# A change to a kernel

A Trainium2 kernel in raw Bass. Each change is traced through the code before it is run; then its result is given, and at the end why.

## The inputs

From the reference program:

~~~python
D_MODEL = 1024
BATCH = 1
SEQ = 256
DEPTH = 2
CHUNK = 64
QBLK = 128
A_HEADS = 4
A_DQK = 64
A_DV = 2 * A_DQK
B_HEADS = 4
B_DH = 128
C_HEADS = 4
C_DK = 128
C_DV = 256
ROPE_BASE = 10000.0
N_BRANCH = 3
D_FF = 2816
CONV_W = 3
LN_EPS = 1e-5
ALPHA = (2 * DEPTH) ** 0.25
BETA = (8 * DEPTH) ** -0.25
SPLITS = (A_HEADS * 2 * A_DQK, A_HEADS * 2 * A_DQK, A_HEADS * A_DV,
          B_HEADS * B_DH, B_HEADS * B_DH, B_HEADS * B_DH, B_HEADS,
          C_HEADS * C_DK, C_HEADS * C_DK, C_HEADS * C_DV, C_HEADS * C_DV,
          N_BRANCH * D_MODEL)
D_IN = int(sum(SPLITS))
SPLIT_IDX = tuple(int(v) for v in np.cumsum(SPLITS)[:-1])
N_MIXERS = 2
N_EVEN = (DEPTH + 1) // 2
N_ODD = DEPTH // 2
ALPHA_2 = (2.0 * DEPTH) ** 0.25
BETA_INIT = (8.0 * DEPTH) ** -0.25
GDN_K_HEADS = 4
GDN_V_HEADS = 8
GDN_HEAD_K = 128
GDN_HEAD_V = 128
GDN_KDIM = GDN_K_HEADS * GDN_HEAD_K
GDN_VDIM = GDN_V_HEADS * GDN_HEAD_V
GDN_CONV = 4
GDN_CHUNK = 64
GDN_QKV = 2 * GDN_KDIM + GDN_VDIM
def setup_inputs(seed=0):
    out = dict(first_inputs(seed))
    for name, value in second_inputs(seed + 1).items():
        if name != "x":
            out[name + "_2"] = value
    return out
def setup_inputs(seed=0):
    import zlib
    import numpy as np
    out = dict(_drawn_inputs(seed))
    spreads = {}
    factors = {'b_in': 4.112,
     'lam_q1': 43.81,
     'lam_k1': 5.207,
     'lam_q2': 8.0,
     'lam_k2': 5.32,
     'g_diff': 8.0,
     'g_ret': 8.0,
     'b_conv': 8.0,
     'a_norm_w_2': 18.332,
     'b_b_in_2': 5.057,
     'b_sinks_2': 8.0,
     'rel_bias_2': 3.052}
    for name, (base, spread) in spreads.items():
        noise = np.random.default_rng([zlib.crc32(name.encode()), seed]).standard_normal(out[name].shape)
        drawn = base * np.exp(spread * noise) if base else spread * noise
        out[name] = __import__('jax').numpy.asarray(drawn.astype(out[name].dtype))
    for name, factor in factors.items():
        out[name] = (out[name] * factor).astype(out[name].dtype)
    return out
~~~

## The kernel

This version passes the check below. Parts that the changes do not touch are left out, as marked.

~~~python
from contextlib import ExitStack
import math
import numpy as np
import concourse.bass as bass
from concourse import mybir
ALU = mybir.AluOpType
ACT = mybir.ActivationFunctionType
F32 = mybir.dt.float32
F32R = mybir.dt.float32r
AX = mybir.AxisListType.X
P = 128
S = 256
NT = S // P
# ... lines 14 to 27 left out
WQ_HEADS, WKV_HEADS, WD = 16, 2, 64
WINDOW = 128
BUCKETS, MAX_DIST = 32, 128
# ... lines 31 to 44 left out
def _layer_loads(l):
# ... lines 46 to 49 left out
    loads += [("bf", 0, 0)] + _halves("C", 6) + _halves("gate", 6)
# ... lines 51 to 59 left out
W_LOADS = {
    "start": [],
    **{p: _layer_loads(l) for l, p in enumerate(LAYERS)},
# ... lines 63 to 72 left out
RING_START = {part: sum(len(RING_LOADS[p]) for p in list(RING_LOADS)[:n]) for n, part in enumerate(RING_LOADS)}
LN_ROWS = ["g0", "b0", "g1", "b1"]
def _layer_rows(l):
# ... lines 76 to 82 stand in the diff
    "start": [],
    **{p: _layer_rows(l) for l, p in enumerate(LAYERS)},
    "middle": [("lnc", 0), ("gconv", 0), ("gpar", 0)] + [("ln1", r) for r in LN_ROWS]
    + [("relb", 0), ("hot", 0), ("tmask", 0), ("bkv", 0), ("bq", 0)] + [("ln2", r) for r in LN_ROWS]
# ... lines 87 to 89 left out
PER_PARTITION = {"adac", "nextc", "lnc", "conv", "gconv", "relb", "hot"}
HALF = 2048
W_WIDTH = {"bf": 32, "ba": 128, "router": 64}
W_SLOTS, R_SLOTS, BANKS = 4, 4, 8
# ... lines 94 to 97 left out
GIVEN = {
# ... lines 99 to 123 left out
    'gate_done': {'layer0': 4, 'layer1': 4},
# ... lines 125 to 192 left out
    return np.ascontiguousarray(np.concatenate([t[n] for n in CONST], 1).astype(np.float32))
def bias_tables():
    dist = 255 - np.arange(384)
    d = np.clip(dist, 0, None)
    exact = BUCKETS // 2
    df = np.maximum(d, 1).astype(np.float32)
    large = exact + (np.log(df / np.float32(exact)) / np.float32(math.log(MAX_DIST / exact))
                     * np.float32(BUCKETS - exact)).astype(np.int32)
    bucket = np.where(d < exact, d, np.minimum(large, BUCKETS - 1))
    ok = (dist >= 0) & (dist < WINDOW)
    hot = np.zeros((P, 512), np.float32)
    hot[:BUCKETS, :384] = (np.arange(BUCKETS)[:, None] == bucket[None, :]) & ok[None, :]
    mask = np.zeros(512, np.float32)
    mask[:384] = np.where(ok, 0.0, NEG)
    return hot, mask
# ... lines 208 to 224 left out
    def nth(self, at, k):
        return self.sem, at.value(self.per, k)
# ... lines 227 to 229 left out
    def __init__(self, n, filled, freed, unit, order, count, start=None):
        self.n, self.filled, self.freed, self.unit = n, filled, freed, unit
        self.order, self.count, self.start = order, count, start or {}
# ... lines 233 to 236 left out
        slot = (i + self.start.get(at.part, 0)) % self.n
        return slot, i // self.n, self.users(slot)
    def slot(self, at, name):
        return self.place(at, name)[0]
    def vacant(self, at, name):
        slot, before, per = self.place(at, name)
# ... lines 243 to 245 left out
    def full(self, at, name):
        slot, before, per = self.place(at, name)
        v = at.value(per, before + 1)
        return self.filled[slot], v * self.unit
# ... lines 250 to 252 left out
    def frees(self, at, name):
        return self.freed[self.slot(at, name)], 1
    def vacated(self, at, name):
        slot, before, per = self.place(at, name)
        return self.freed[slot], at.value(per, before + 2)
# ... lines 258 to 264 left out
    def slot(self, e, j):
        return (e * E_LOADS + j) % E_SLOTS if isinstance(e, int) else j % E_OVER
# ... lines 267 to 276 left out
    def frees(self, e, j):
        return self.freed[self.slot(e, j)], 1
    def vacated(self, e, j):
        return self.freed[self.slot(e, j)], self.turn(e, j, 2)
    def fills(self, e, j):
        return self.filled[self.slot(e, j)], 16
    def full(self, e, j):
        return self.filled[self.slot(e, j)], self.turn(e, j, 1) * 16
# ... lines 285 to 290 left out
        self.n, self.at = 0, None
    def count(self):
        self.n += 1
        return self.n
    def enter(self, part, turn=None):
        self.at, self.n = Pass(part, turn), 0
def program(nc, ins, out):
    ctx = ExitStack()
    with ctx:
# ... lines 300 to 317 left out
        R = sb("R", [P, R_SLOTS, 512])
# ... lines 319 to 345 left out
        spread = nc.dram_tensor("spread", (WQ_HEADS, P, 384), F32, kind="Internal").ap()
# ... lines 347 to 375 left out
        zCg = view(14352, NT, 1024)
# ... lines 377 to 381 left out
        yA, yB, yC = zA[:, :, 0:512], zB[:, :, 0:512], zCqk
        ada_slots = view(18448, 2, HALF)
        hTs = hT_high, hT_low
        yATs, yBTs = both(7680, 9224, 4, S), both(2048, 3072, 4, S)
# ... lines 386 to 408 left out
        relrow = view(5632, 384)
# ... lines 410 to 463 left out
        def expert_raw(e, j):
            slot = stream.slot(e, j)
            if slot > 6:
                return consts[:, spare] if slot == 7 else R[:, :, :].rearrange("p a b -> p (a b)")
# ... lines 468 to 504 left out
        rows = Ring(R_SLOTS, [sem(f"rows_in{i}") for i in range(R_SLOTS)],
                    [sem(f"rows_freed{i}") for i in range(R_SLOTS)], 16, R_LOADS,
                    {p: len(n) for p, n in R_LOADS.items()})
# ... lines 508 to 510 left out
        out_written, bias_out, bias_in = sem("out_written"), sem("bias_out"), sem("bias_in")
        pe_step, act_done, dve_done = sem("pe_step"), sem("act_done"), sem("dve_done")
# ... lines 513 to 532 left out
        gate_pre, gate_done = sig("gate_pre"), sig("gate_done")
# ... lines 534 to 551 left out
        def _(sp):
# ... lines 553 to 556 left out
            def load_row(at, name, src):
                sp.wait_ge(*rows.vacant(at, name))
                slot = rows.slot(at, name)
                sp.dma_start(R[:, slot, :], src).then_inc(*rows.fills(at, name))
            def row_source(at, name):
# ... lines 562 to 565 left out
                return ins["rows_" + at.part][n:n + 1, :].to_broadcast([P, 512])
            def load_all(at, after, inputs=None):
# ... lines 568 to 573 left out
                for n, name in enumerate(loads):
# ... lines 575 to 592 left out
            sp.dma_start(csil, ins["c_columns"]).then_inc(c_in, 16)
            sp.dma_start(consts[:, 0:2 * P], ins["constants"][:, 0:2 * P]).then_inc(consts_in, 16)
            for l in range(DEPTH):
# ... lines 596 to 602 stand in the diff
                    after["A", 0, 1] = [("adac", 0), ("lam", 0)]
                else:
                    after["ada", 0, 1], after["A", 0, 1] = [("adac", 0)], [("lam", 0)]
# ... lines 606 to 610 left out
            after = {("qkv", QKV[0], 0): [("lnc", 0), ("gconv", 0), ("gpar", 0)],
                     ("gout", 1, 1): [("ln1", r) for r in LN_ROWS],
                     ("up", 9, 0): [("relb", 0), ("hot", 0), ("tmask", 0)],
                     ("down", 10, 0): [("bkv", 0), ("bq", 0), ("ln2", "g0"), ("ln2", "b0")],
                     ("wq", 0, 1): [("ln2", "g1")],
# ... lines 616 to 648 left out
        def _(pool):
            for s in weights.freed + stream.freed + main_highs.freed + adas.freed + rows.freed + psum.freed:
                pool.sem_inc(s, 1)
            for p in LAYERS:
                at = Pass(p)
                for name in ADA_LOADS[p]:
# ... lines 655 to 657 left out
                        pool.wait_ge(*group_split.nth(at, 20))
                    pool.wait_ge(*adas.vacant(at, name))
                    n = W_LOADS[p].index(name)
# ... lines 661 to 668 stand in the diff
        @block.tensor
        def _(pe):
            mm, turn_over = nc.tensor.matmul, nc.tensor.transpose
# ... lines 672 to 680 left out
            def product(bank, lhs, rhs, start, stop):
                mm(bank, lhs[0], rhs[0], start=start, stop=False)
                mm(bank, lhs[0], rhs[1], start=False, stop=False)
                return mm(bank, lhs[1], rhs[0], start=False, stop=stop)
            def chunk(name, w, src, kt, width, after=None, by_token=False):
                halves = (kt * width + HALF - 1) // HALF
                each = kt // halves
                for half in range(halves):
# ... lines 689 to 715 left out
                    yield
# ... lines 717 to 856 left out
            def ada_row(c):
# ... lines 858 to 861 left out
                mm(bank[:, :], ones, acc_, start=True, stop=True).then_inc(*psum.fills(at, ("ada", c)))
# ... lines 863 to 1065 left out
            def cum_log(t):
                pe.wait_ge(*g_spread.nth(at, t + 1))
                for q in range(2):
                    pe.wait_ge(*psum.vacant(at, ("G", t, q)))
                    bank = banks[psum.slot(at, ("G", t, q))]
                    for i in range(4):
                        hh = 4 * q + i
                        mm(bank[:, i * P:(i + 1) * P], upto, gplus[t][:, hh, :], start=True, stop=False)
                        last = mm(bank[:, i * P:(i + 1) * P], gminus[t][:, hh, :], upto, start=False, stop=True)
                    last.then_inc(*psum.fills(at, ("G", t, q)))
            for n, i in enumerate(QKV):
# ... lines 1077 to 1082 left out
                if n == 3:
# ... lines 1084 to 1086 left out
                    mm(bank[:, 0:16], upto, decays, start=True, stop=True)
                    mm(bank[:, 16:32], ones, decays, start=True, stop=True).then_inc(*psum.fills(at, ("cum", 0)))
                if n == 4:
                    cum_log(0)
                if n == 5:
# ... lines 1092 to 1094 left out
                    for m in range(16):
                        f, t = (m % 4 + 4) if m < 8 else m % 4, m // 4 % 2
                        last = mm(bank[:, m:m + 1], gsq[:, f, toks[t]], ones[:, 0:1], start=True, stop=True)
# ... lines 1098 to 1130 left out
            def zs():
                for c in range(2):
                    yield from chunk(("z", c), ("z", c), hTs, KD, 512)
# ... lines 1134 to 1183 left out
            for q in range(2):
# ... lines 1185 to 1188 left out
                for i in range(4):
                    hh = 4 * q + i
                    mm(bank[:, i * P:(i + 1) * P], gtT[1][:, hh, :], gvb[:, 1, hh, :], start=True, stop=False)
                    last = mm(bank[:, i * P:(i + 1) * P], gaT[1][:, hh, :], gst[:, hh, :], start=False, stop=True)
# ... lines 1193 to 1230 left out
            hand_back()
            pe.wait_ge(*rows.full(at, ("relb", 0)))
            pe.wait_ge(*rows.full(at, ("hot", 0)))
# ... lines 1234 to 1240 stand in the diff
            run(chunk(("wkv", 0), ("wkv", 0), hTs, KD, 256, 12, True))
            run(chunk(("wq", 0), ("wq", 0), hTs, KD, 512))
            hand_back()
# ... lines 1244 to 1248 left out
            def late_queries():
                parts_ = [[v.rearrange("p (k n) -> p k n", k=4) for v in split_weights(("wq", 1, half))]
                          for half in range(2)]
                for c in range(2):
                    for t in range(NT):
# ... lines 1254 to 1265 left out
                        yield
# ... lines 1267 to 1273 left out
                    yield
            def output(kind, q, n):
                pe.wait_ge(*low_ready.nth(at, 2 * SPLIT[at.part].index((kind, n, 0)) + 2))
                parts_ = [v.rearrange("p (k n) -> p k n", k=4) for v in split_weights((kind, n, 0))]
                for t in range(NT):
# ... lines 1279 to 1290 left out
                    yield
            def woven():
                yield from late_queries()
                transposes("woT", wo, KD, y_ready, 4, 0, 1, quarters=(0,))
                yield
                for n in range(2):
                    yield from output("woa", 0, n)
# ... lines 1298 to 1333 left out
            mm(bank[:, 0:NE], upto, places[:, 0, :], start=True, stop=True)
            mm(bank[:, NE:2 * NE], ones, places[:, 0, :], start=True, stop=False)
            mm(bank[:, NE:2 * NE], upto, places[:, 1, :], start=False, stop=True)
            mm(bank[:, 2 * NE:3 * NE], ones, places[:, 0, :], start=True, stop=False)
            mm(bank[:, 2 * NE:3 * NE], ones, places[:, 1, :], start=False,
               stop=True).then_inc(*psum.fills(at, ("count", 0)))
            def gather(first=False, wide=1):
                pe.wait_ge(*select_ready.nth(at, 1))
                n = wide * P
                for q in range(2 * wide):
# ... lines 1344 to 1347 left out
                    for i in range(4 // wide):
                        f = (4 // wide * q + i) * P
                        for t in range(NT):
                            mm(bank[:, i * n:(i + 1) * n], xins[0][:, t, f:f + P], select[:, t, 0:n],
                               start=t == 0, stop=False)
                            last = mm(bank[:, i * n:(i + 1) * n], xins[1][:, t, f:f + P], select[:, t, 0:n],
# ... lines 1354 to 1361 left out
            def back(name):
                for half in range(2):
                    for t in range(NT):
                        pe.wait_ge(*psum.vacant(at, (name, t, half)))
                        bank = banks[psum.slot(at, (name, t, half))]
                        mm(bank[:, :], selectT[:, t, :], chosen_out[0][:, half, :], start=True, stop=False)
                        last = mm(bank[:, :], selectT[:, t, :], chosen_out[1][:, half, :], start=False, stop=True)
# ... lines 1369 to 1471 left out
        def _(act):
# ... lines 1473 to 1636 left out
            for l in range(DEPTH):
# ... lines 1638 to 1685 left out
                high_tiles("yA", 1, yATs)
                high(1)
                act.wait_ge(*gate_pre.nth(a.at, 1))
                do(zCg, zCg, ACT.Silu).then_inc(*gate_done.event(a.at))
                act.wait_ge(*gate_done.last(a.at))
                for n, g in enumerate((gA, gB, gC)):
                    act.wait_ge(*gate_pre.nth(a.at, 2 + n))
                    do(g[:, :, :], g[:, :, :], ACT.Sigmoid).then_inc(*gate_done.event(a.at))
                    act.wait_ge(*gate_done.last(a.at))
                    if n == 1:
                        high_tiles("yB", 1, yBTs)
# ... lines 1697 to 1699 left out
                high_tiles("yC", 2, yCTs)
# ... lines 1701 to 1722 left out
            conv = R[:, rows.slot(a.at, ("gconv", 0)), :]
# ... lines 1724 to 1960 left out
        def _(dve):
# ... lines 1962 to 1964 left out
            def add_row(job, r, dst, width=512, plus=None):
                dve.wait_ge(*psum.full(v.at, job))
                bank = banks[psum.slot(v.at, job)]
                if plus is None:
                    tt(dst, bank[:, 0:width], r[:, 0:width], ALU.add).then_inc(*psum.frees(v.at, job))
                    dve.wait_ge(*psum.vacated(v.at, job))
                else:
                    stt(dst, bank[:, 0:width], plus, r[:, 0:width], ALU.add, ALU.add).then_inc(*psum.frees(v.at, job))
# ... lines 1973 to 1979 left out
            def low(n):
                for _ in range(n):
                    lower_weight(v.at, next(state["split"]))
# ... lines 1983 to 2005 left out
            def low_tiles(name, n, dst, first=0):
                for q in range(first, n):
                    for t in range(NT):
                        job = (name, t, q)
                        state["group"] += 1
                        dve.wait_ge(*group_high.nth(v.at, state["group"]))
                        f, cols = slice(4 * q, 4 * q + 4), slice(t * P, (t + 1) * P)
                        hi = dst[0][:, f, cols].bitcast(F32)
                        dve.wait_ge(*psum.full(v.at, job))
                        bank = banks[psum.slot(v.at, job)]
                        tt(dst[1][:, f, cols], bank[:, :].rearrange("p (a i) -> p a i", a=4), hi,
                           ALU.subtract).then_inc(*psum.frees(v.at, job))
                        dve.wait_ge(*psum.vacated(v.at, job))
                        dve.nop().then_inc(*group_split.event(v.at))
# ... lines 2020 to 2086 left out
            def fold(g, b, sh, sc, to):
# ... lines 2088 to 2091 left out
                tt(modc[:, to + 8:to + 16], modc[:, to + 8:to + 16], modc[:, sh:sh + 8], ALU.add).then_inc(dve_done, 1)
                dve.wait_ge(dve_done, v.count())
            def ada_in(c):
# ... lines 2095 to 2104 left out
                if c == 0:
                    tt(m, bank[:, 4:8], m, ALU.add).then_inc(dve_done, 1)
# ... lines 2107 to 2125 left out
            def stat(t):
                V.bn_aggr(meanvar[:, t, :], stats[:, 2 * t:2 * t + 2, :]).then_inc(dve_done, 1)
                dve.wait_ge(dve_done, v.count())
                ts(inv[:, t:t + 1], meanvar[:, t, 1:2], EPS, None, ALU.add).then_inc(*var_ready.event(v.at))
# ... lines 2130 to 2147 left out
            def scale_x(at, name, n, signal=None):
# ... lines 2149 to 2153 left out
                tt(half, half, g.unsqueeze(1).to_broadcast([P, NT, 512]), ALU.mult).then_inc(*rows.frees(at, (name, f"g{n}")))
                dve.wait_ge(*rows.vacated(at, (name, f"g{n}")))
                tt(half, half, b.unsqueeze(1).to_broadcast([P, NT, 512]), ALU.add).then_inc(*rows.frees(at, (name, f"b{n}")))
# ... lines 2157 to 2159 left out
            def residual(jobs, gate, alpha, last=True):
                for job in jobs:
# ... lines 2162 to 2165 left out
                    if gate is None:
                        stt(dst, dst, alpha, bank[:, :], ALU.mult, ALU.add).then_inc(*psum.frees(v.at, job))
                        dve.wait_ge(*psum.vacated(v.at, job))
                    else:
                        tt(work[:, 0:512], bank[:, :], mod[:, gate + n, :], ALU.mult).then_inc(*psum.frees(v.at, job))
                        dve.wait_ge(*psum.vacated(v.at, job))
                        stt(dst, dst, alpha, work[:, 0:512], ALU.mult, ALU.add).then_inc(dve_done, 1)
# ... lines 2173 to 2184 left out
            def shifted_rows(name, scale, shift, between=lambda q: None, dst=hTs):
# ... lines 2186 to 2191 left out
                for q in range(2):
# ... lines 2193 to 2198 left out
                    for i in range(4):
                        f = 4 * q + i
                        o = ts(hT[:, f, P:S], bank[:, i * P:(i + 1) * P], scale[:, f:f + 1], shift[:, f:f + 1],
                               ALU.mult, ALU.add)
# ... lines 2203 to 2223 left out
            def hidden_conv(n, hid, taps, between):
                def gate(j):
# ... lines 2226 to 2236 left out
                for j in range(n):
# ... lines 2238 to 2241 left out
                    stt(c[:, 1:S], u[:, 0:S - 1], taps[:, n + j:n + j + 1], c[:, 1:S], ALU.mult, ALU.add).then_inc(dve_done, 1)
                    dve.wait_ge(dve_done, v.count())
                    stt(c[:, 2:S], u[:, 0:S - 2], taps[:, j:j + 1], c[:, 2:S], ALU.mult, ALU.add).then_inc(*hid_pre.event(v.at))
                    dve.wait_ge(*hid_pre.last(v.at))
                    if j:
                        gate(j - 1)
# ... lines 2248 to 2250 left out
                gate(n - 1)
                rest(n - 2)
                rest(n - 1)
            def mask(kind, h_, t, u, maps, scale, bias):
                K = (t + 1) * P
                b = u % 2
                for m in range(maps):
# ... lines 2258 to 2260 left out
                    stt(scores[:, b, m, 0:K], bank[:, 0:K], scale, bias(m, K), ALU.mult, ALU.add).then_inc(*psum.frees(v.at, job))
# ... lines 2262 to 2270 left out
            for l in range(DEPTH):
# ... lines 2272 to 2274 left out
                if not l:
# ... lines 2276 to 2278 left out
                    V.tensor_copy(modc[:, 0:64], R[:, rows.slot(v.at, ("adac", 0)), 0:64]
# ... lines 2280 to 2293 left out
                def lam_row():
                    dve.wait_ge(*rows.full(v.at, ("lam", 0)))
                    r = R[:, rows.slot(v.at, ("lam", 0)), :]
# ... lines 2297 to 2310 left out
                def take_chunk(kind, c, dst, signal):
                    dve.wait_ge(*rows.full(v.at, (kind, c)))
                    r = R[:, rows.slot(v.at, (kind, c)), :]
# ... lines 2314 to 2322 left out
                for n in range(6):
# ... lines 2324 to 2332 left out
                    if l and n == 0:
                        dve.wait_ge(*rows.full(v.at, ("adac", 0)))
                        V.tensor_copy(modc[:, 16:64], R[:, rows.slot(v.at, ("adac", 0)), 16:64]
# ... lines 2336 to 2342 left out
                r = R[:, rows.slot(v.at, ("bf", 0)), :]
                dve.wait_ge(*psum.full(v.at, ("bf", 0)))
                tt(logf[:, 0:8].rearrange("p (t h) -> p t h", t=NT),
                   banks[psum.slot(v.at, ("bf", 0))][:, 0:8].rearrange("p (t h) -> p t h", t=NT),
# ... lines 2347 to 2353 stand in the diff
                        r = R[:, rows.slot(v.at, (kind, c)), :]
                        for t in range(NT):
                            add_row((kind, c, t), r, dst(t))
# ... lines 2357 to 2359 left out
                        if kind == "gate" and c % 2:
                            dve.nop().then_inc(*gate_pre.event(v.at))
                    for c in range(6):
                        part = (zCqk, zCv, zCg)[c // 2]
                        one("C", c, lambda t: part[:, t, (c % 2) * 512:(c % 2 + 1) * 512])
                        yield
                    for c in range(6):
                        g = (gA, gB, gC)[c // 2]
                        one("gate", c, lambda t: g[:, t, (c % 2) * 512:(c % 2 + 1) * 512])
                        yield
                bg = background()
                def a_out(u):
# ... lines 2372 to 2374 left out
                    V.tensor_copy(yA[:, u % NT, (u // NT) * P:(u // NT + 1) * P], bank[:, 0:P]).then_inc(*psum.frees(v.at, job))
                    dve.wait_ge(*psum.vacated(v.at, job))
                def b_out(u):
# ... lines 2378 to 2381 left out
                    ts(yB[:, u % NT, hh * P:(hh + 1) * P], bank[:, 0:P],
# ... lines 2383 to 2386 left out
                def log_forget():
# ... lines 2388 to 2390 left out
                    yield
                    dve.wait_ge(*forget_exp.nth(v.at, 1))
                    ts(t8, t8, 1.0, None, ALU.add).then_inc(dve_done, 1)
                    dve.wait_ge(dve_done, v.count())
                    dve.nop().then_inc(*forget_pre.event(v.at))
                    yield
# ... lines 2397 to 2399 left out
                    yield
                forgets = log_forget()
                def spread_forget():
# ... lines 2403 to 2408 stand in the diff
                        if t == 0:
                            i.then_inc(dve_done, 1)
                            dve.wait_ge(dve_done, v.count())
# ... lines 2412 to 2417 stand in the diff
                    mask("A", u // NT, u % NT, u, 2, A_DQK ** -0.5, lambda m, K: blocks[:, 2 * P - K:2 * P])
# ... lines 2419 to 2424 stand in the diff
                    if u < 7:
                        mask_a(u + 1)
# ... lines 2427 to 2433 left out
                    stt(scores[:, b, 0, 0:K], scores[:, b, 0, 0:K], rsum[:, b, 0:1],
                                      scores[:, b, 1, 0:K], ALU.mult, ALU.add).then_inc(*probs.event(v.at))
# ... lines 2436 to 2444 left out
                    low(1)
                    if u in (2, 3, 4):
# ... lines 2447 to 2454 stand in the diff
                def sums_a():
                    for t in range(NT):
                        sq = work[:, 0:512]
                        tt(sq, yA[:, t, :], yA[:, t, :], ALU.mult).then_inc(dve_done, 1)
# ... lines 2459 to 2461 left out
                        if t == NT - 1:
                            ts(invs, invs, 1.0 / P, EPS, ALU.mult, ALU.add).then_inc(*var_ready.event(v.at))
                            dve.wait_ge(*var_ready.last(v.at))
                def scale_a():
                    std(8)
                    dve.wait_ge(*rows.full(v.at, ("gdiff", 0)))
                    g = R[:, rows.slot(v.at, ("gdiff", 0)), :]
                    for t in range(NT):
                        ya = yA[:, t, :].rearrange("p (h f) -> p h f", h=A_HEADS)
                        tt(ya, ya, invs[:, 4 * t:4 * t + 4].unsqueeze(2).to_broadcast([P, A_HEADS, P]), ALU.mult).then_inc(dve_done, 1)
                        dve.wait_ge(dve_done, v.count())
                        stt(yA[:, t, :], yA[:, t, :], lam[:, 3:4], g, ALU.mult, ALU.mult).then_inc(*y_ready.event(v.at))
                        dve.wait_ge(*y_ready.last(v.at))
                    dve.nop().then_inc(*rows.frees(v.at, ("gdiff", 0)))
                def rotate(t, s):
# ... lines 2477 to 2479 left out
                    cs = cos[:, t, :].unsqueeze(1).to_broadcast([P, C_HEADS, 64])
                    sn = sin[:, t, :].unsqueeze(1).to_broadcast([P, C_HEADS, 64])
# ... lines 2482 to 2491 left out
                    tt(t2, w[0], w[2], ALU.add).then_inc(dve_done, 1)
                    dve.wait_ge(dve_done, v.count())
                mask_b(8)
                for u in range(8, 16):
# ... lines 2496 to 2500 left out
                    dve.wait_ge(*probs.last(v.at))
                    if u % 2:
# ... lines 2503 to 2513 stand in the diff
                        dve.nop().then_inc(*zC_ready.event(v.at))
                b_out(15)
# ... lines 2516 to 2523 stand in the diff
                        bank = banks[psum.slot(v.at, job)]
                        n, o = S - j * P, j * S
# ... lines 2526 to 2530 left out
                    for t in range(NT):
# ... lines 2532 to 2535 left out
                        dve.wait_ge(dve_done, v.count())
                        V.bn_aggr(meanvar[:, 4 * t + h_, :], stats[:, 0, :]).then_inc(dve_done, 1)
# ... lines 2538 to 2573 stand in the diff
                        job = ("p", b_, n, t)
                        dve.wait_ge(*psum.full(v.at, job))
                        bank = banks[psum.slot(v.at, job)]
# ... lines 2577 to 2580 left out
                        else:
                            tt(work[:, 0:512], bank[:, :], g[:, t, cols], ALU.mult).then_inc(*psum.frees(v.at, job))
                            dve.wait_ge(*psum.vacated(v.at, job))
                            i = tt(mix[:, t, cols], mix[:, t, cols], work[:, 0:512], ALU.add)
# ... lines 2585 to 2587 left out
                            else:
                                i.then_inc(*signal.event(v.at))
                                dve.wait_ge(*signal.last(v.at))
# ... lines 2591 to 2596 stand in the diff
                gated(1, 0)
                low(1)
                gated(1, 1)
                low(1)
                dve.wait_ge(*gate_done.nth(v.at, 4))
                gated(2, 0, h_ready)
                low(1)
                low_tiles("mT", 1, mixTs)
                low(1)
                gated(2, 1, h_ready)
                low_tiles("mT", 2, mixTs, 1)
# ... lines 2608 to 2613 left out
                def keep_taps(q):
                    if q == 0:
                        dve.wait_ge(*rows.full(v.at, ("conv", 0)))
                        V.tensor_copy(taps_kept[:, :], R[:, rows.slot(v.at, ("conv", 0)), 0:88]
                                      ).then_inc(*rows.frees(v.at, ("conv", 0)))
                        dve.wait_ge(*rows.vacated(v.at, ("conv", 0)))
# ... lines 2620 to 2634 left out
                for c in range(FF1 // 256 - 2):
# ... lines 2636 to 2638 left out
                    if c == 0 and l + 1 < DEPTH:
                        dve.wait_ge(*rows.full(v.at, ("nextc", 0)))
                        V.tensor_copy(modc[:, 0:16], R[:, rows.slot(v.at, ("nextc", 0)), 0:16]
# ... lines 2642 to 2662 left out
            V.tensor_copy(modc[:, 0:48], R[:, rows.slot(v.at, ("lnc", 0)), 0:48]
# ... lines 2664 to 2666 left out
            par = R[:, rows.slot(v.at, ("gpar", 0)), :]
# ... lines 2668 to 2674 left out
            tt(d16, pairs_[:, :, 8:16], par[:, 8:16].unsqueeze(1).to_broadcast([P, NT, GV]), ALU.add
# ... lines 2676 to 2679 left out
            def spread8(col):
                return col.unsqueeze(2).to_broadcast([P, GV, P])
            def pairs8(t):
                return gkn[:, t, :, :].unsqueeze(2).to_broadcast([P, GK, 2, P])
# ... lines 2684 to 2688 left out
            eye = ident.unsqueeze(1).to_broadcast([P, GV, P])
# ... lines 2690 to 2692 left out
            def mask_decays(t):
                for q in range(2):
                    dve.wait_ge(*psum.full(v.at, ("G", t, q)))
                    bank = banks[psum.slot(v.at, ("G", t, q))]
                    tt(gdec[t][:, halves[q], :], bank[:, :].rearrange("p (a i) -> p a i", a=4),
                       causal[:, P:2 * P].unsqueeze(1).to_broadcast([P, 4, P]), ALU.add
                       ).then_inc(*psum.frees(v.at, ("G", t, q)))
            dve.wait_ge(*rows.full(v.at, ("gconv", 0)))
            taps = R[:, rows.slot(v.at, ("gconv", 0)), :]
            for n, p in enumerate(QKV):
                dve.wait_ge(*g_tap.nth(v.at, n + 1))
                u = banks[psum.slot(v.at, ("qkv", p))]
                for back in range(1, GDN_TAPS):
                    for g in range(2):
# ... lines 2707 to 2709 left out
                        i = stt(c[:, back:S], s[:, 0:S - back], taps[:, tap:tap + 1], c[:, back:S], ALU.mult, ALU.add)
# ... lines 2711 to 2718 left out
                if n == 1:
                    dve.wait_ge(*g_gated.nth(v.at, 1))
                    ts(t16, t16, 1.0, None, ALU.add).then_inc(*g_gate.event(v.at))
                    low(1)
                if n == 2:
                    dve.wait_ge(*g_gated.nth(v.at, 2))
                    stt(decays, decays, 0.0, t16, ALU.max, ALU.add).then_inc(dve_done, 1)
                    dve.wait_ge(dve_done, v.count())
                    stt(d16, d16, -1.0, cums[:, 0:8].unsqueeze(1).to_broadcast([P, NT, GV]), ALU.mult, ALU.mult
# ... lines 2728 to 2742 left out
                if n == 5:
                    dve.wait_ge(*psum.full(v.at, ("ss", 0)))
                    bank = banks[psum.slot(v.at, ("ss", 0))]
                    ts(norms, bank[:, 0:16], GDN_EPS, None, ALU.add).then_inc(*psum.frees(v.at, ("ss", 0)))
# ... lines 2747 to 2781 left out
            def mask_pair(t, lv):
# ... lines 2783 to 2787 left out
                tt(gbT[t], gaT[t], levels[:, lv, :].unsqueeze(1).to_broadcast([P, GV, P]), ALU.mult
# ... lines 2789 to 2792 left out
            def first(t):
                for q in range(2):
                    dve.wait_ge(*psum.full(v.at, ("U", t, 0, q)))
                    bank = banks[psum.slot(v.at, ("U", t, 0, q))]
                    tt(gt[t][:, halves[q], :], ident.unsqueeze(1).to_broadcast([P, 4, P]),
# ... lines 2798 to 2822 left out
            for lv in range(1, LEVELS):
# ... lines 2824 to 2836 left out
                if lv == 2:
                    tt(split8(gdec[1]), pairs8(1), split8(spread8(cums[:, 0:8])), ALU.mult).then_inc(*g_kd.event(v.at))
                    ts(qscale.rearrange("p (a b) -> p a b", b=2), norms[:, 8:16].unsqueeze(2).to_broadcast([P, 8, 2]),
# ... lines 2840 to 2842 left out
                if lv in (3, 4):
# ... lines 2844 to 2847 left out
                    tt(z3, z3, nw.unsqueeze(1).to_broadcast([P, GV, P]), ALU.mult).then_inc(dve_done, 1)
# ... lines 2849 to 2858 left out
            def square(t):
# ... lines 2860 to 2866 left out
                ts(var, var, GDN_EPS, None, ALU.add).then_inc(*g_var.event(v.at))
            def normalise(t):
# ... lines 2869 to 2874 left out
                for q in range(2):
                    o3 = go[:, t, q * 512:(q + 1) * 512].rearrange("p (h f) -> p h f", h=4)
                    tt(o3, o3, tmp[:, 8 * t + 4 * q:8 * t + 4 * q + 4].unsqueeze(2).to_broadcast([P, 4, P]),
# ... lines 2878 to 2896 left out
            for q in range(2):
                dve.wait_ge(*psum.full(v.at, ("oa", q)))
                bank = banks[psum.slot(v.at, ("oa", q))]
                tt(go[:, 1, q * 512:(q + 1) * 512].rearrange("p (a i) -> p a i", a=4),
                   bank[:, :].rearrange("p (a i) -> p a i", a=4),
                   e16[:, 1, 4 * q:4 * q + 4].unsqueeze(2).to_broadcast([P, 4, P]), ALU.mult
# ... lines 2903 to 2908 left out
            for q in range(2):
# ... lines 2910 to 2913 left out
                tt(cols, cols, bank[:, :], ALU.add).then_inc(*psum.frees(v.at, ("ob", 1, q)))
# ... lines 2915 to 2929 left out
            hidden(FF2 // P, hid2, between_up2)
            dve.wait_ge(*rows.full(v.at, ("tmask", 0)))
# ... lines 2932 to 2938 stand in the diff
            dve.nop().then_inc(*rows.frees(v.at, ("relb", 0)))
            dve.nop().then_inc(*rows.frees(v.at, ("tmask", 0)))
            dve.nop().then_inc(*rows.frees(v.at, ("hot", 0)))
# ... lines 2942 to 2946 left out
            r = R[:, rows.slot(v.at, ("bkv", 0)), :]
# ... lines 2948 to 2950 left out
            for t in range(NT):
                i = V.tensor_copy(wkd[:, t, :].rearrange("p (g d f) -> p g d f", g=2, d=2),
                                  wkv[:, t, 0:128].rearrange("p (g f) -> p g f", g=2).unsqueeze(2)
                                  .to_broadcast([P, 2, 2, WD]))
# ... lines 2955 to 2964 left out
            r = R[:, rows.slot(v.at, ("bq", 0)), :]
# ... lines 2966 to 2970 left out
            def late_query(c, t):
                dve.wait_ge(*rows.full(v.at, ("bq", 1)))
                r = R[:, rows.slot(v.at, ("bq", 1)), c * 256:(c + 1) * 256]
# ... lines 2974 to 2979 left out
            sinks = R[:, rows.slot(v.at, ("sink", 0)), :]
            dve.wait_ge(bias_in, 16)
            def w_out(u):
# ... lines 2983 to 2985 left out
                tt(wo[:, t, hp * P:(hp + 1) * P].rearrange("p (m f) -> p m f", m=2),
                          bank[:, 0:P].rearrange("p (m f) -> p m f", m=2),
                          rinv[:, u % 3, :].unsqueeze(2).to_broadcast([P, 2, WD]), ALU.mult).then_inc(*psum.frees(v.at, ("Wo", hp, t)))
                dve.wait_ge(*psum.vacated(v.at, ("Wo", hp, t)))
            def window_mask(u):
                hp, t = divmod(u, NT)
                K, b = (t + 1) * P, u % 3
                for m in range(2):
# ... lines 2994 to 2996 left out
                    stt(wscores[:, b, m, 0:K], bank[:, 0:K], WD ** -0.5, wbias[:, 2 * hp + m, 2 * P - K:2 * P],
                        ALU.mult, ALU.add).then_inc(*psum.frees(v.at, job))
# ... lines 2999 to 3004 left out
                tt(wsink[:, b, :], wmax[:, b, :], sinks[:, 2 * hp:2 * hp + 2], ALU.add).then_inc(*masked.event(v.at))
            ts(negative, sinks[:, 0:WQ_HEADS], -1.0, None, ALU.mult).then_inc(dve_done, 1)
            dve.wait_ge(dve_done, v.count())
            window_mask(0)
            for u in range(16):
# ... lines 3010 to 3013 left out
                tt(wsum[:, b, :], wsum[:, b, :], wsink[:, b, :], ALU.add).then_inc(dve_done, 1)
# ... lines 3015 to 3027 left out
                if u == 10:
                    low_tiles("woT", 1, woTs)
# ... lines 3030 to 3035 left out
            low_tiles("woT", 2, woTs, 1)
# ... lines 3037 to 3058 left out
            other = lg.unsqueeze(2).to_broadcast(all_pairs)
            own = lg.unsqueeze(3).to_broadcast(all_pairs)
# ... lines 3061 to 3065 left out
            tt(eq, eq, below.unsqueeze(1).to_broadcast(all_pairs), ALU.mult).then_inc(dve_done, 1)
            dve.wait_ge(dve_done, v.count())
            tt(gt_, gt_, eq, ALU.add).then_inc(dve_done, 1)
# ... lines 3069 to 3080 left out
            V.tensor_copy(work[:, 0:3 * NE], bank[:, 0:3 * NE]).then_inc(*psum.frees(v.at, ("count", 0)))
# ... lines 3082 to 3084 left out
            ts(places, places, -1.0, None, ALU.add).then_inc(dve_done, 1)
            dve.wait_ge(dve_done, v.count())
            index = const("slots")
            def spread_gates():
                V.reduce_max(nmax[:, 0, :], lg, axis=AX).then_inc(dve_done, 1)
                dve.wait_ge(dve_done, v.count())
                tt(tm, lg, nmax[:, 0, :].unsqueeze(2).to_broadcast([P, NT, NE]), ALU.subtract).then_inc(*route_pre.event(v.at))
# ... lines 3092 to 3099 left out
                tt(gates, gates, nmax[:, 0, :].unsqueeze(2).to_broadcast([P, NT, NE]), ALU.mult).then_inc(dve_done, 1)
                dve.wait_ge(dve_done, v.count())
            def list_over():
# ... lines 3103 to 3115 left out
                tt(hits, number.unsqueeze(1).to_broadcast([P, OVER, NE]),
                   index[:, 0:OVER].unsqueeze(2).to_broadcast([P, OVER, NE]), ALU.is_equal).then_inc(dve_done, 1)
                dve.wait_ge(dve_done, v.count())
                tt(hits, hits, more.unsqueeze(1).to_broadcast([P, OVER, NE]), ALU.mult).then_inc(dve_done, 1)
                dve.wait_ge(dve_done, v.count())
                tt(hits, hits, index[:, 0:NE].unsqueeze(1).to_broadcast([P, OVER, NE]), ALU.mult).then_inc(dve_done, 1)
# ... lines 3122 to 3167 left out
            def back(name):
                for half in range(2):
                    for t in range(NT):
# ... lines 3171 to 3173 left out
                        tt(dst, dst, bank[:, :], ALU.add).then_inc(*psum.frees(v.at, (name, t, half)))
# ... lines 3175 to 3187 left out
            def expert(e, first, upto, own, picks, block, take=None, owed=False, aside=None):
# ... lines 3189 to 3199 left out
                for c in range(FFE // 256):
# ... lines 3201 to 3215 left out
                    if c == 5:
                        for side, e_ in enumerate(picks):
# ... lines 3218 to 3289 left out
def _pack(slots, width=HALF):
    out = np.zeros((len(slots), P, width), np.float32)
    for i, s in enumerate(slots):
# ... lines 3293 to 3296 left out
    at = 0
# ... lines 3298 to 3302 left out
def pack(i):
    arrays = {"constants": constants(), "x": i["x"].reshape(S, D),
              "c_columns": np.ascontiguousarray(i["c"].reshape(KD, P).T)}
    for l in range(DEPTH):
# ... lines 3307 to 3316 left out
        names += [("C", n) for n in range(6)] + [("gate", n) for n in range(6)]
# ... lines 3318 to 3331 left out
        for n, g in enumerate(i["g_ret"][l].reshape(2, 512)):
            named["gret", n] = _row(g)
# ... lines 3334 to 3341 left out
        for n, a in enumerate([*i["w_conv"][l], i["b_conv"][l]]):
            taps[:, n * nf:(n + 1) * nf] = a.reshape(nf, P).T
        def modulation(l):
            m = np.zeros((P, 512), np.float32)
            for n, a in enumerate((0, 2, 6, 8)):
                m[:, 8 * n:8 * n + 8] = column(i["b_ada"][l].reshape(12, 512)[a:a + 2])
            for n, a in enumerate((i["ln_g"][l, 0], i["ln_b"][l, 0], i["ln_g"][l, 1], i["ln_b"][l, 1])):
                m[:, 32 + 8 * n:40 + 8 * n] = column(a)
            return m
        named["adac", 0], named["conv", 0] = modulation(l), taps
# ... lines 3352 to 3366 left out
    hot, mask = bias_tables()
# ... lines 3368 to 3372 left out
    bias += ln(lng[1, 0], lnb[1, 0])
    arrays["rows_middle"] = np.stack(bias)
    gconv = np.zeros((P, 512), np.float32)
# ... lines 3376 to 3382 stand in the diff
    arrays["cols_middle"] = np.stack([lnc, gconv, relb, hot])
    arrays["rows_end"] = np.stack(ln(lng[1, 1], lnb[1, 1]))
    e = np.empty((NE, E_LOADS, P, HALF), np.float32)
    for n in range(NE):
        for k, s in enumerate(_pairs(i["moe_w_gate_2"][0, n], i["moe_w_up_2"][0, n])
# ... lines 3388 to 3401 left out
~~~

## The check

Each version is built for the chip and then run in the instruction-level simulator with its race detector on. The run must end, and the outputs must be finite and agree with the reference within bounds. A version can fail by a data race, a semaphore race, a deadlock, NaN or inf, wrong values, a read of memory that it has not written, or a refusal by the build. The simulator fills memory that was never written with NaN and refuses most reads of bytes that still belong to an earlier tile.

## Change 1, to the kernel above

~~~diff
--- before.py
+++ after.py
@@ -76,7 +76,8 @@
     rows = [("A", 0), ("adac", 0), ("lam", 0), ("ada", 4), ("A", 1), ("ada", 5), ("A", 2)]
     rows = rows if l else [("adac", 0)] + [r for r in rows if r[0] != "adac"]
     rows += [("B", c) for c in range(3)] + [("bf", 0)] + [("C", c) for c in range(6)] + [("gdiff", 0)]
-    rows += [("gate", c) for c in range(6)] + [("gret", 0), ("gret", 1), ("conv", 0)]
+    rows += [("gate", c) for c in range(2)] + [("gret", 0), ("gret", 1)]
+    rows += [("gate", c) for c in range(2, 6)] + [("conv", 0)]
     rows += [("ln1", r) for r in LN_ROWS] + [("ada", 10), ("ada", 11)]
     return rows + ([] if l + 1 == DEPTH else [("nextc", 0)]) + [("ln2", r) for r in LN_ROWS]
 R_LOADS = {
@@ -596,7 +597,7 @@
                 at = Pass(LAYERS[l])
                 after = {("out", 0, 1): [("conv", 0)],
                          ("C", 5, 1): [("gdiff", 0)],
-                         ("gate", 5, 1): [("gret", 0), ("gret", 1)],
+                         ("gate", 1, 1): [("gret", 0), ("gret", 1)],
                          ("out", 1, 1): [("ln1", r) for r in LN_ROWS],
                          ("down", 10, 0): [("ln2", r) for r in LN_ROWS]}
                 if l:
@@ -661,8 +662,8 @@
                     pool.dma_start(ada_slots[:, adas.slot(at, name), :], ins["w_" + p][n]).then_inc(*adas.fills(at, name))
             at = Pass("middle")
             pool.wait_ge(*bias_made.nth(at, 1))
-            pool.dma_start(spread, relrow[0:WQ_HEADS, :].unsqueeze(1).to_broadcast([WQ_HEADS, P, 384])
-                           ).then_inc(bias_out, 16)
+            pool.dma_start(spread.rearrange("h (g r) n -> (h g) r n", r=WQ_HEADS),
+                           relrow.unsqueeze(1).to_broadcast([P, WQ_HEADS, 384])).then_inc(bias_out, 16)
             pool.wait_ge(bias_out, 16)
             shifted = bass.AP(spread.tensor, P - 1, [[383, P], [P * 384, WQ_HEADS], [1, S]])
             pool.dma_start(wbias, shifted).then_inc(bias_in, 16)
@@ -1234,7 +1235,7 @@
             relb, hot = rows.slot(at, ("relb", 0)), rows.slot(at, ("hot", 0))
             pe.wait_ge(*psum.vacant(at, ("rel", 0)))
             bank = banks[psum.slot(at, ("rel", 0))]
-            mm(bank[0:WQ_HEADS, 0:384], R[0:BUCKETS, relb, 0:WQ_HEADS], R[0:BUCKETS, hot, 0:384],
+            mm(bank[:, 0:384], R[0:BUCKETS, relb, 0:P], R[0:BUCKETS, hot, 0:384],
                start=True, stop=True).then_inc(*psum.fills(at, ("rel", 0)))
             down(hid2, FF2 // P)
             norm_transposes("wxT", 1)
@@ -2347,7 +2348,6 @@
                    r[:, 0:4].unsqueeze(1).to_broadcast([P, NT, 4]), ALU.add).then_inc(*psum.frees(v.at, ("bf", 0)))
                 dve.wait_ge(*psum.vacated(v.at, ("bf", 0)))
                 dve.nop().then_inc(*rows.frees(v.at, ("bf", 0)))
-                low(1)
                 def background():
                     def one(kind, c, dst):
                         dve.wait_ge(*rows.full(v.at, (kind, c)))
@@ -2403,6 +2403,7 @@
                     for t in range(NT):
                         V.tensor_copy(forget[:, t, :, :], f3[:, t, :].unsqueeze(2).to_broadcast([P, B_HEADS, S])).then_inc(dve_done, 1)
                         dve.wait_ge(dve_done, v.count())
+                        yield
                     for t in range(NT):
                         i = ts(forget_neg[:, t, :, :], f3[:, t, :].unsqueeze(2).to_broadcast([P, B_HEADS, P]),
                                -1.0, None, ALU.mult)
@@ -2412,6 +2413,8 @@
                         else:
                             i.then_inc(*forget_ready.event(v.at))
                             dve.wait_ge(*forget_ready.last(v.at))
+                    yield
+                spreads = spread_forget()
                 if not l:
                     dve.wait_ge(consts_in, 32)
                 def mask_a(u):
@@ -2419,6 +2422,7 @@
                 def mask_b(u):
                     mask("B", (u - 8) // NT, u % NT, u, 1, 1.0, lambda m, K: causal[:, 2 * P - K:2 * P])
                 mask_a(0)
+                low(1)
                 for u in range(8):
                     h_, t = divmod(u, NT)
                     K, b = (t + 1) * P, u % 2
@@ -2447,8 +2451,8 @@
                         next(forgets)
                     if u == 4:
                         fold(32, 40, 16, 24, 64)
-                    if u == 5:
-                        spread_forget()
+                    if u in (5, 6, 7):
+                        next(spreads)
                 next(bg)
                 a_out(7)
                 low(1)
@@ -2503,11 +2507,11 @@
                         next(bg)
                     if u > 8:
                         b_out(u - 1)
+                    if u == 15:
+                        scale_a()
                     low(1)
                     if u == 13:
                         sums_a()
-                    if u == 14:
-                        scale_a()
                     if 9 <= u < 13:
                         rotate((u - 9) // 2, (u - 9) % 2)
                     if u in (10, 12):
@@ -2516,8 +2520,25 @@
                 dve.nop().then_inc(*y_ready.event(v.at))
                 dve.nop().then_inc(*y_ready.event(v.at))
                 low(1)
+                low_tiles("yA", 1, yATs)
+                def gate_gains():
+                    dve.wait_ge(*gate_done.nth(v.at, 1))
+                    for n in range(2):
+                        dve.wait_ge(*rows.full(v.at, ("gret", n)))
+                        g = R[:, rows.slot(v.at, ("gret", n)), :]
+                        for t in range(NT):
+                            zc = zCg[:, t, n * 512:(n + 1) * 512]
+                            i = tt(zc, zc, g, ALU.mult)
+                            if t < NT - 1:
+                                i.then_inc(dve_done, 1)
+                                dve.wait_ge(dve_done, v.count())
+                            else:
+                                i.then_inc(*rows.frees(v.at, ("gret", n)))
+                                dve.wait_ge(*rows.vacated(v.at, ("gret", n)))
                 for h_ in range(C_HEADS):
                     flat = scores[:, h_ % 2, :, :].rearrange("p m k -> p (m k)")
+                    if h_ == 2:
+                        low_tiles("yB", 1, yBTs)
                     for j in range(NT):
                         job = ("Cs", h_, j)
                         dve.wait_ge(*psum.full(v.at, job))
@@ -2538,36 +2559,24 @@
                         dve.wait_ge(dve_done, v.count())
                         V.tensor_copy(yC[:, t, h_ * C_DV:(h_ + 1) * C_DV], bank[:, 0:C_DV]).then_inc(*psum.frees(v.at, job))
                         dve.wait_ge(*psum.vacated(v.at, job))
-                    if h_ == 0:
-                        low_tiles("yA", 1, yATs)
-                    if h_ == 2:
-                        low_tiles("yB", 1, yBTs)
                     low(1)
+                    if h_ == 1:
+                        gate_gains()
                 next(bg)
                 low(1)
                 ts(invs, meanvar[:, 0:8, 1], EPS, None, ALU.add).then_inc(*var_ready.event(v.at))
                 dve.wait_ge(*var_ready.last(v.at))
                 std(8)
-                dve.wait_ge(*gate_done.nth(v.at, 1))
-                dve.wait_ge(*rows.full(v.at, ("gret", 0)))
-                g0 = R[:, rows.slot(v.at, ("gret", 0)), :]
-                dve.wait_ge(*rows.full(v.at, ("gret", 1)))
-                g1 = R[:, rows.slot(v.at, ("gret", 1)), :]
                 for t in range(NT):
                     for h_ in range(C_HEADS):
                         yc = yC[:, t, h_ * C_DV:(h_ + 1) * C_DV]
                         ts(yc, yc, meanvar[:, 4 * t + h_, 0:1], invs[:, 4 * t + h_:4 * t + h_ + 1],
                              ALU.subtract, ALU.mult).then_inc(dve_done, 1)
                         dve.wait_ge(dve_done, v.count())
-                    for n, g in enumerate((g0, g1)):
-                        yc = yC[:, t, n * 512:(n + 1) * 512]
-                        tt(yc, yc, g, ALU.mult).then_inc(dve_done, 1)
-                        dve.wait_ge(dve_done, v.count())
                     tt(yC[:, t, :], yC[:, t, :], zCg[:, t, :], ALU.mult).then_inc(*y_ready.event(v.at))
                     dve.wait_ge(*y_ready.last(v.at))
-                    low(1)
-                dve.nop().then_inc(*rows.frees(v.at, ("gret", 0)))
-                dve.nop().then_inc(*rows.frees(v.at, ("gret", 1)))
+                    if t == 0:
+                        low(1)
                 def gated(b_, n, signal=None):
                     g = (gA, gB, gC)[b_]
                     for t in range(NT):
@@ -2591,6 +2600,7 @@
                 dve.wait_ge(*gate_done.nth(v.at, 2))
                 for n in range(2):
                     gated(0, n)
+                low(1)
                 low_tiles("yC", 2, yCTs)
                 low(1)
                 dve.wait_ge(*gate_done.nth(v.at, 3))
@@ -2932,7 +2942,7 @@
             r = R[:, rows.slot(v.at, ("tmask", 0)), :]
             dve.wait_ge(*psum.full(v.at, ("rel", 0)))
             bank = banks[psum.slot(v.at, ("rel", 0))]
-            tt(relrow[0:WQ_HEADS, :], bank[0:WQ_HEADS, 0:384], r[0:WQ_HEADS, 0:384], ALU.add
+            tt(relrow, bank[:, 0:384], r[:, 0:384], ALU.add
                ).then_inc(*psum.frees(v.at, ("rel", 0)))
             dve.wait_ge(*psum.vacated(v.at, ("rel", 0)))
             dve.nop().then_inc(*bias_made.event(v.at))
@@ -3376,7 +3386,7 @@
     for n in range(GDN_TAPS):
         gconv[:, 16 * n:16 * n + 16] = i["a_conv_w_2"][0][n].reshape(16, P).T
     relb = np.zeros((P, 512), np.float32)
-    relb[:BUCKETS, :WQ_HEADS] = i["rel_bias_2"]
+    relb[:BUCKETS, :P] = np.repeat(i["rel_bias_2"], P // WQ_HEADS, 1)
     lnc = np.zeros((P, 512), np.float32)
     for n, (a, b) in enumerate(((0, 0), (0, 1), (1, 0))):
         lnc[:, 16 * n:16 * n + 8], lnc[:, 16 * n + 8:16 * n + 16] = column(lng[a, b]), column(lnb[a, b])
~~~

### Trace

**Step 1. Hunks, in order.**
- Row list: `gret 0/1` move from behind `gate 5` to behind `gate 1` in the 4-slot ring `R`.
- SP `after`: the `gret` rows are issued behind weight `("gate", 1, 1)`.
- Pool: `spread` is written from 128 partitions of `relrow`, 16 copies each.
- PE `rel` matmul: output `bank[:, 0:384]`, stationary operand 32x128.
- DVE: one `low(1)` moves from behind `bf` to behind `mask_a(0)`.
- `spread_forget` becomes a generator, advanced at u = 5, 6, 7.
- `scale_a()` moves from u = 14, behind `low(1)`, to u = 15, ahead of `low(1)`.
- `low_tiles("yA")` moves ahead of the C heads and `low_tiles("yB")` to the start of head 2. New `gate_gains` runs after head 1 and multiplies `gret` into `zCg`.
- The tail loses the `gret` multiplies and one `low(1)`; a `low(1)` is added ahead of `low_tiles("yC")`.
- `relrow` add on 128 partitions; `relb` packed with every head repeated 8 times.

**Step 2. Relative bias.** `np.repeat(rel_bias, 8, 1)` makes column 8h+g head h. The matmul puts head h on partitions 8h..8h+7, contraction 32, 384 fp32 columns = 1536 bytes, inside one bank. The destination `"h (g r) n -> (h g) r n"` with r = 16 gives g = 8, so partition 8h+g writes rows 16g..16g+15 of head h. All 128 rows of each head are covered once. `tmask` is not in `PER_PARTITION`, and such rows arrive by `to_broadcast([P, 512])`, so all 128 partitions are written. `relrow` is a 128-partition view. The DMA repeats its source only, which is allowed. `pool.wait_ge(bias_out, 16)` still stands before the skewed read.

**Step 3. `spread_forget`.** There are two yields in the first loop and one at the end, and three `next` calls. The third call runs the negatives and `forget_ready`, then stops at the final yield, so no StopIteration. All of it is issued at u = 7, before `mask_b(8)`. Whether PE waits on `forget_ready` earlier is in unprinted lines; nothing printed shows it.

**Step 4. Arithmetic of `gret`.** Before: yC * g * silu(z). After: yC * (silu(z) * g). The value is the same apart from rounding. `gate_gains` waits `gate_done` 1, which is the Silu of `zCg`. The final product on the same engine follows the `rows.vacated` waits. This closes for values.

**Step 5. Row ring.** Call the index of `gdiff` k. New order: gdiff k, gate0 k+1, gate1 k+2, gret0 k+3, gret1 k+4, gate2 k+5, gate3 k+6, gate4 k+7, gate5 k+8. With `R_SLOTS` = 4, gret1 takes the slot of gdiff. `load_row` runs `sp.wait_ge(*rows.vacant(at, name))` in SP's stream, so gret1 blocks SP until `dve.nop().then_inc(*rows.frees(v.at, ("gdiff", 0)))` at the end of `scale_a`. In the old order the row in gdiff's slot was gate3.

What lies behind gret1 on SP? It is issued two weights after `("gate", 1, 1)`, so the weight halves `("gate", 3, 0)` and later ones, plus the gate2 row, are behind it. Question: does DVE need any of them before `scale_a`?

**Step 6. Counting lowers.** C and gate have 12 halves each: C is #1..#12, gate0 and gate1 are #13..#16, gate2 is #17 and #18. `low(1)` takes the next weight in order.

New printed lowers from `mask_a(0)` until `scale_a`: 1 after `mask_a(0)`, 8 in u = 0..7, 1 after `a_out(7)`, 7 in u = 8..14. That is 17. At u = 15 `scale_a()` precedes `low(1)`. Even if the first of these lowers were #1, the lower at u = 14 would be #17, the first half of gate2.

Could the first of them be a weight earlier than C's? Work back from the end. The last `next(bg)` stands after the heads. The gate generator must have finished gate5 there, since `gated(2, 0, ...)` waits `gate_done` 4 and no other printed call stands between. Gate5's product needs #24 lowered. Printed lowers between `scale_a` and that call: u = 15 gives 1, the one after `b_out(15)` 1, heads 4, so 6. Hence 24 - 6 = 18 must be lowered before `scale_a`, so #17 and #18 fall before it.

**Step 7. Test of the count against the passing order.** There `scale_a` ran behind the u = 14 lower, with 19 halves lowered, through the first half of gate3. The row blocked by gdiff was gate3, whose halves are #19 and #20, first lowered at u = 14. The old order fits, since that row goes out behind both of these halves. In the new order the block starts ahead of #19 while `scale_a` has moved later. Five lines of the head loop are left out (2526 to 2530); three or more extra lowers there would be needed to change the result, and those lines stand where the score product and its signals belong.

**Step 8. The cycle.** At u = 13 or 14 DVE runs `lower_weight` for gate3's first half and waits on a weight SP has not issued. SP waits in `load_row` for gret1 on the freed semaphore of gdiff's slot. That increment comes from `scale_a`, later in DVE's own stream. Each engine's stream is in order, so neither advances. No other engine frees gdiff.

**Step 9. Remaining places.** `low_tiles("yB")` at the start of head 2 needs ACT's `high_tiles("yB")`, which follows `gate_pre` 3, an event of gate3. That requires gate3's `next(bg)` before head 2; its position is partly unprinted, so this stays a second possible wait cycle. `low_tiles("yA")` follows `scale_a` on DVE, and ACT raises it before the gates, so it closes. gate4 and gate5 rows need gret0 and gret1 freed by `gate_gains` after head 1, also dependent on unprinted calls.

**Step 10. Weighing.** The bias path, the forget generator and the gain product hold. The certain-looking fault is the gret1 row waiting for gdiff ahead of weights that DVE must lower before it frees gdiff. It occurs in layer 0, on every schedule, before any value is output. The forecast is a deadlock between SP and DVE; the residual doubt is in the unprinted lines.

Verdict before the run: it deadlocks (chance of passing: 9 in 100).

### Result

The version deadlocked.

~~~text
DeadlockException: Deadlock detected!
simulate(): machine quiescent with 11 timeline(s) still parked — deadlock:
  Core 0: SP waits for DVE, DVE waits for ACT, ACT waits for SP.
  The program has branches, so an instruction said to be still to come may never run.
  Core 0: SP is stuck at I-186 (DMACopy, kernel.py:561): rows_freed1 (Sem141) is 5 and must be >= 6. DVE I-24287 (EventSemaphore, just before kernel.py:1979) would add 1, but comes 16 instructions after I-24258, where DVE is stuck; 21 more instructions would add to it.
  Core 0: DVE is stuck at I-24258 (TensorTensor, kernel.py:1979): high_ready1 (Sem133) is 30 and must be >= 31. ACT I-19160 (Activation, kernel.py:1496) would add 1, but ACT is stuck at it; 193 more instructions would add to it.
  Core 0: ACT is stuck at I-19160 (Activation, kernel.py:1496): weights_in3 (Sem103) is 144 and must be >= 160. SP I-188 (DMACopy, kernel.py:557) would add 16, but comes 1 instruction after I-186, where SP is stuck; 48 more instructions would ad
~~~

## Trying a fix

Step 8 found this cycle. SP's I-186 needs `rows_freed1` at 6 for `gret` 1; `gdiff` frees it at DVE I-24287. DVE I-24258 needs ACT I-19160, whose `weights_in3` fill is SP I-188, behind I-186. `gate` 3 must take that slot instead.

~~~diff
--- before.py
+++ after.py
@@ -77,6 +77,6 @@
     rows = rows if l else [("adac", 0)] + [r for r in rows if r[0] != "adac"]
     rows += [("B", c) for c in range(3)] + [("bf", 0)] + [("C", c) for c in range(6)] + [("gdiff", 0)]
-    rows += [("gate", c) for c in range(2)] + [("gret", 0), ("gret", 1)]
-    rows += [("gate", c) for c in range(2, 6)] + [("conv", 0)]
+    rows += [("gate", c) for c in range(4)] + [("gret", 0), ("gret", 1)]
+    rows += [("gate", c) for c in range(4, 6)] + [("conv", 0)]
     rows += [("ln1", r) for r in LN_ROWS] + [("ada", 10), ("ada", 11)]
     return rows + ([] if l + 1 == DEPTH else [("nextc", 0)]) + [("ln2", r) for r in LN_ROWS]
@@ -598,5 +598,5 @@
                 after = {("out", 0, 1): [("conv", 0)],
                          ("C", 5, 1): [("gdiff", 0)],
-                         ("gate", 1, 1): [("gret", 0), ("gret", 1)],
+                         ("gate", 3, 1): [("gret", 0), ("gret", 1)],
                          ("out", 1, 1): [("ln1", r) for r in LN_ROWS],
                          ("down", 10, 0): [("ln2", r) for r in LN_ROWS]}
~~~

`gate` 3 again takes the slot of `gdiff`, as in the passing kernel, so the weights of `gate` 2 go out first, and so do those of `gate` 3. The `gret` rows follow `gate` 0 and 1, and `gate` 4 and 5 follow `gate` 2 and 3, so no gate row waits for `gate_gains`. The remaining risk is the moved `low_tiles` of `yA` and `yB`, whose partners on PE and ACT are largely unprinted; passing is somewhat likelier than not. Chance of passing: 64 in 100.

The patched version passed the check.

The run confirms that the cycle is gone and that the moved `low_tiles` calls pass in this row order; no run tested each hunk alone, and the patched version was not run on a chip. The patch cures the fault but gives up issuing the `gret` rows ahead of `gate` 2 and 3. "`gate` 3 must take that slot instead" is too strong: freeing `gdiff` before the blocked lower would also break the cycle. Where the `gate` rows go out among the weights is set in left-out lines of `load_all`, so "the weights of `gate` 2 go out first" rests on those lines.

## Why change 1 failed

A blocking wait in an in-order stream must not stand ahead of work that its own release needs. The rule comes from the code and the message. Before the change the `gate 3` row held this place in the ring, behind both halves of `gate 3`. A chip would hang likewise (not run), since the Trainium skill's hang page lists unsatisfiable semaphore waits as a cause.

The trace in hindsight. Steps 5 to 8 decided it. Step 7's "Five lines of the head loop are left out" is false: lines 2532 to 2535 of that loop are left out too. Its "three or more extra lowers there would be needed" is also false: 18 less 2 leaves 16, so two could keep #17 out. Step 8, and step 10's "deadlock between SP and DVE", leave out ACT, which the message puts in the cycle, so "Step 8 found this cycle" says too much. The link through `lower_weight` and the count of lowers rested on left-out lines; the message confirms the link, though it does not name u = 13 or 14. Step 9's possible second cycle at `low_tiles("yB")` is not a fault: the patched version keeps that call at the start of head 2 and passes. Its remark on the `gate4` and `gate5` rows no longer applies there, since they follow `gate 2` and `gate 3` in their slots.

To carry over. When a load moves forward in an in-order issue stream with a ring of slots, compute which earlier user holds its slot, and check that the consumer can free that slot without needing any load queued behind the moved one.
